# A change to a kernel

A Trainium2 kernel in Tile. Each change is traced through the code before it is run; then its result is given, and at the end why.

## The reference

~~~python
import numpy as np
def setup_inputs():
    batch, seq, dim = 32, 256, 1024
    return {
        "x": np.random.randn(batch, seq, dim).astype(np.float32),
        "y": np.random.randn(batch, seq, dim).astype(np.float32),
    }
def reference(x: np.ndarray, y: np.ndarray) -> np.ndarray:
    batch, seq, dim = x.shape
    result = np.zeros((batch, seq, dim * 2), dtype=np.float32)
    result[..., 0::2] = x
    result[..., 1::2] = y
    return result.astype(np.float32)
import numpy as _np_drawn
_drawn = setup_inputs
def setup_inputs():
    _np_drawn.random.seed(255864058)
    return _drawn()
~~~

## The kernel

This version passes the check below.

~~~python
import concourse.bass as bass
import concourse.tile as tile
from concourse import mybir
def _interleave(nc, x, y, out):
    P = 128
    W = 8192
    H = W // 2
    total = 1
    for s in x.shape:
        total *= s
    n = total // (P * W)
    assert n * P * W == total
    def rows(ap, names, k):
        flat = ap.rearrange("b s d -> (b s d)")
        return flat[k * names : (k + 1) * names].rearrange("(p w) -> p w", p=P)
    fp32 = mybir.dt.float32
    xt = [nc.alloc_sbuf_tensor(f"xt{b}", [P, W], fp32).ap() for b in (0, 1)]
    yt = [nc.alloc_sbuf_tensor(f"yt{b}", [P, W], fp32).ap() for b in (0, 1)]
    ot = [nc.alloc_sbuf_tensor(f"ot{b}", [P, W], fp32).ap() for b in (0, 1)]
    xsem = [nc.alloc_semaphore(f"xsem{b}") for b in (0, 1)]
    hsem = nc.alloc_semaphore("hsem")
    ysem = [nc.alloc_semaphore(f"ysem{b}") for b in (0, 1)]
    woven = nc.alloc_semaphore("woven")
    osem = [nc.alloc_semaphore(f"osem{b}") for b in (0, 1)]
    xs = [rows(x, P * W, k) for k in range(n)]
    ys = [rows(y, P * W, k) for k in range(n)]
    os_ = [rows(out, 2 * P * W, k) for k in range(n)]
    nc.sync.dma_start(out=xt[0][:, :H], in_=xs[0][:, :H]).then_inc(xsem[0], 16)
    nc.scalar.dma_start(out=xt[0][:, H:], in_=xs[0][:, H:]).then_inc(hsem, 16)
    for k in range(n):
        b = k % 2
        if k >= 2:
            nc.sync.wait_ge(woven, 4 * (k - 2) + 3)
        if k:
            nc.sync.dma_start(out=xt[b], in_=xs[k]).then_inc(xsem[b], 16)
        if k >= 2:
            nc.sync.wait_ge(woven, 4 * (k - 2) + 4)
        nc.sync.dma_start(out=yt[b], in_=ys[k]).then_inc(ysem[b], 16)
    for k in range(n):
        b = k % 2
        for h in (0, 1):
            c = slice(h * H, (h + 1) * H)
            if h == 0:
                nc.vector.wait_ge(xsem[b], 16 * (k // 2 + 1))
            elif k == 0:
                nc.vector.wait_ge(hsem, 16)
            if k:
                nc.vector.wait_ge(osem[h], 16 * k)
            nc.vector.tensor_copy(out=ot[h][:, 0::2], in_=xt[b][:, c]).then_inc(woven, 1)
            if h == 0:
                nc.vector.wait_ge(ysem[b], 16 * (k // 2 + 1))
            nc.vector.tensor_copy(out=ot[h][:, 1::2], in_=yt[b][:, c]).then_inc(woven, 1)
    for k in range(n):
        for h in (0, 1):
            nc.scalar.wait_ge(woven, 4 * k + 2 * h + 2)
            nc.scalar.dma_start(
                out=os_[k][:, h * W : (h + 1) * W], in_=ot[h]
            ).then_inc(osem[h], 16)
    nc.scalar.wait_ge(osem[0], 16 * n)
    used = sorted(s.num for s in [*xsem, hsem, *ysem, woven, osem[0]])
    assert used == list(range(used[0], used[-1] + 1)), used
    nc.scalar.sem_clear(range(used[0], used[-1] + 1))
    nc.scalar.nop(nofuse=True).wait_op(osem[1], 16 * n, "sem-ge").then_inc(
        osem[1], -16 * n
    )
def kernel_body(tc, x, y, out):
    nc = tc.nc
    tc.close()
    tc.compile()
    _interleave(nc, x, y, out)
    blocks = nc.main_func.blocks
    for engine in (mybir.EngineType.SP, mybir.EngineType.Activation):
        opening = blocks[0].instructions
        at, moved = next(
            (b, i)
            for b in blocks[1:]
            for i in b.instructions
            if i.engine == engine and i.opcode == "DMACopy"
        )
        assert not (moved.sync_info and moved.sync_info.on_wait)
        body = at.instructions
        body.remove(moved)
        gate = next(
            n
            for n, i in enumerate(opening)
            if i.engine == engine and i.opcode == "Drain"
        )
        opening.insert(gate, moved)
        at.instructions = body
        blocks[0].instructions = opening
_INS = ['x', 'y']
_OUTS = [((32, 256, 2048), 'float32')]
def kernel(**inputs):
    import numpy as _np
    import concourse.bacc as _bacc
    import concourse.tile as _tile
    from concourse import mybir as _mybir
    from concourse.bass_utils import run_bass_kernel_spmd as _run
    nc = _bacc.Bacc("TRN2", target_bir_lowering=False, num_devices=1)
    arrays, args = {}, []
    for name in _INS:
        a = _np.ascontiguousarray(inputs[name])
        if a.dtype.kind in "iu":
            a = a.astype(_np.int64)
        arrays[f"in_{name}_dram"] = a
        args.append(nc.dram_tensor(f"in_{name}_dram", a.shape, _mybir.dt.from_np(a.dtype), kind="ExternalInput").ap())
    for i, (shape, dtype) in enumerate(_OUTS):
        dt = _mybir.dt.from_np(_np.dtype(dtype))
        args.append(nc.dram_tensor(f"out_{i}_dram", shape, dt, kind="ExternalOutput").ap())
    with _tile.TileContext(nc) as tc:
        kernel_body(tc, *args)
    r = _run(nc, [arrays], core_ids=[0])
    got = tuple(r.results[0][f"out_{i}_dram"] for i in range(len(_OUTS)))
    return got[0]
~~~

## The check

Each version is built for the chip and then run in the instruction-level simulator with its race detector on. The run must end, and the outputs must be finite and agree with the reference within bounds. A version can fail by a data race, a semaphore race, a deadlock, NaN or inf, wrong values, a read of memory that it has not written, or a refusal by the build. The simulator fills memory that was never written with NaN and refuses most reads of bytes that still belong to an earlier tile. Tile gives a tile its slot at its first write; tiles of one tag take their slots in the order in which the code first writes them, while other ready work may be reordered; a deadlock over slots is found when the kernel is built.

## Change 1, to the kernel above

~~~diff
--- before.py
+++ after.py
@@ -56,11 +56,11 @@
             nc.scalar.dma_start(
                 out=os_[k][:, h * W : (h + 1) * W], in_=ot[h]
             ).then_inc(osem[h], 16)
-    nc.scalar.wait_ge(osem[0], 16 * n)
+    nc.sync.wait_ge(osem[0], 16 * n)
     used = sorted(s.num for s in [*xsem, hsem, *ysem, woven, osem[0]])
     assert used == list(range(used[0], used[-1] + 1)), used
-    nc.scalar.sem_clear(range(used[0], used[-1] + 1))
-    nc.scalar.nop(nofuse=True).wait_op(osem[1], 16 * n, "sem-ge").then_inc(
+    nc.sync.sem_clear(range(used[0], used[-1] + 1))
+    nc.sync.nop(nofuse=True).wait_op(osem[1], 16 * n, "sem-ge").then_inc(
         osem[1], -16 * n
     )
 def kernel_body(tc, x, y, out):
~~~

### Trace

1. The diff has one region, the tail of `_interleave`.
   - `nc.scalar.wait_ge(osem[0], 16 * n)` becomes `nc.sync.wait_ge(...)`; it touches semaphore `osem[0]`.
   - `nc.scalar.sem_clear(...)` becomes `nc.sync.sem_clear(...)`; it touches `xsem[0..1]`, `hsem`, `ysem[0..1]`, `woven`, `osem[0]`.
   - The nop that waits for `osem[1]` at `16 * n` and subtracts `16 * n` moves from scalar to sync.
   - No buffer, shape, slice or DMA changes.

2. Sizes. `total` = 32·256·1024 = 8388608 and P·W = 1048576, so n = 8. `osem[0]` and `osem[1]` each receive eight increments of 16, ending at 128. `woven` receives four increments per k, ending at 32. The contiguity assert sees the same allocation order, so it holds as before. Six tiles of 32 KiB per partition total 192 KiB, unchanged.

3. Sync's stream. k=0: loads `xt[0]`, `yt[0]`. k=2: waits for woven 3, then 4. k=4: waits for 11, then 12. k=7: `4 * (k - 2) + 3` = 23, then 24. The new tail follows directly: wait for `osem[0]` >= 128, clear, nop. The highest `woven` value that sync itself observes is 24.

4. Scalar's stream. k=0: waits for woven 2 and stores `ot[0]`, then 4 and stores `ot[1]`. k=4: waits for 18 and 20. k=7, h=0: waits for 30 and issues the eighth store with `osem[0]`. k=7, h=1: waits for 32 and issues the eighth store with `osem[1]`. In the old version the clear came after this wait in scalar's own stream, so no wait on `woven` could remain. That program order is what the change removes.

5. Vector's stream at k=7. h=0: waits for `xsem[1]` at 64 and `osem[0]` at 112, copies, woven 29; waits for `ysem[1]` at 64, copies, woven 30. h=1: waits for `osem[1]` at 112, copies, woven 31; copies, woven 32.

6. Question: does `osem[0]` >= 128 imply that `woven` is finished with? The value 128 needs the k=7, h=0 store, which needs woven 30. Nothing in that chain needs the k=7, h=1 copies, the increments 31 and 32, or scalar's `wait_ge(woven, 32)`. Sync's earlier waits reach 24 only. So the clear of `woven` is unordered with two vector increments and with scalar's last wait. This suspicion stays open as a real fault.

7. Consequence if the clear comes early. With woven at 30, a clear to 0 followed by two increments gives 2, and scalar waits for 32 for ever; sync's nop then waits for `osem[1]` at 128, which never comes. If the clear lands after 32 is posted but before scalar sees it, the result is the same hang.

8. Likely timing. The k=7, h=0 store moves 128·32 KiB = 4 MiB, about 10 µs at the Trainium skill's DMA fabric rate. The last two copies take 4096 elements each, at most about 4.3 µs each at 0.96 GHz at one element per cycle. They also wait for `osem[1]` at 112, from a store issued before the k=7, h=0 store. The copies therefore probably finish before `osem[0]` reaches 128. The DMA page says completion is not FIFO per issuing engine, so this is timing only and not an ordering.

9. Other cleared semaphores. `xsem`, `ysem`: vector's last waits (k=7, h=0) precede woven 30, hence precede the store that brings `osem[0]` to 128. `hsem`: waited on at k=0, also before. `osem[0]`: vector's last wait is at 112, before woven 29; scalar has no wait on it now. These close through the woven 30 chain.

10. The nop on `osem[1]`. Vector's last wait is 112 at k=7, h=1, before woven 32 and before scalar issues the final store. Value 128 needs all eight stores, so the decrement is ordered after that wait. This closes.

11. `kernel_body` moves the first DMACopy of SP and Activation into the opening. Those are still `xt[0][:, :H]` and `xt[0][:, H:]`, neither carrying a wait. The added sync instructions lie after all its DMAs. SyncE is described as the engine for semaphore operations, so legality raises no concrete objection. The data path and output values are untouched.

12. Weighing. The single fault is the clear of `woven` on sync, unordered with scalar's wait for 32 and with vector's increments to 31 and 32. It is unordered on every schedule; the hang of step 7 needs an unfavourable timing that step 8 makes unlikely. The forecast is that the race detector reports a semaphore race on `woven`, with a hang as the lesser possibility.

Verdict before the run: it fails with a semaphore race (chance of passing: 6 in 100).

### Result

The version failed with a semaphore race.

~~~text
SemaphoreRace: SP (I-208) clears semaphore 105:woven from 32 to 0 but is not ordered after these increments of it, which may then land after it:
  DVE (I-173) (incremented it to 31)
  DVE (I-174) (incremented it to 32)
~~~

## Trying a fix

Step 6 found this fault: SP's clear of `woven` from 32 follows only `osem[0]` at 128, which rests on woven 30, so DVE's I-173 (31) and I-174 (32) are unordered. A wait on `osem[1]` also covers scalar's last wait; waiting on `woven` would not.

~~~diff
--- before.py
+++ after.py
@@ -58,4 +58,5 @@
             ).then_inc(osem[h], 16)
     nc.sync.wait_ge(osem[0], 16 * n)
+    nc.sync.wait_ge(osem[1], 16 * n)
     used = sorted(s.num for s in [*xsem, hsem, *ysem, woven, osem[0]])
     assert used == list(range(used[0], used[-1] + 1)), used
~~~

`osem[1]` reaches 128 only after scalar has passed its wait for woven 32 and issued the eighth store, so both increments and that wait precede the clear. Eight stores of 16 give exactly 128, nothing lowers it before the nop, and no producer waits on sync's tail, so no deadlock arises. The nop's own wait stays satisfied. The remaining risk is an unseen complaint about moving the clear to SP. Chance of passing: 93 in 100.

The patched version passed the check.

The run confirms that waiting for both output semaphores on SP removes the report; the patched version was not run on a chip. It cures the fault and keeps the whole tail on sync. It gives up the overlap of the clear with the last store, whose completion now comes first, and leaves the nop's own wait for `osem[1]` redundant. That a wait on `woven` would not do follows from the code and was not tested.

## Why change 1 failed

A clear that closes a semaphore's use must be ordered after every increment of it and every wait on it in that use. The message states the half about increments; the code gives the half about waits, since a chip would be exposed too: an early clear would leave scalar waiting for a count that never arrives. That takes unlikely timing and was not run. Before the change, scalar's own program order protected these lines: its last wait on `woven` stood ahead of the clear.

The trace in hindsight. Step 6 decided it, and the recount of its counts and of steps 3 to 5 agrees. The message bears out the two increments. It does not name scalar's last wait, which step 6 also called unordered; by the code that wait was equally unordered with the clear on sync, and the patched version orders it too. The value being cleared fits step 8's estimate that the copies finish first. The hang of step 7 stays not run. The pass with the nop still on sync agrees with step 10.

To carry over. When a semaphore clear moves to another engine, recount which waits in the new engine's own stream cover the last increment of every semaphore in the cleared range, and the last wait on it elsewhere; a wait on a different semaphore may prove only an earlier count.
